# A change to a kernel

A Trainium2 kernel in raw Bass. Each change is traced through the code before it is run; then its result is given, and at the end why.

## The inputs

From the reference program:

~~~python
D_MODEL = 1024
BATCH = 1
SEQ = 512
DEPTH = 2
HEAD_DIM = 64
BLK = 128
NEG = -1e30
RMS_EPS = 1e-6
FOX_HEADS = 8
DIL_HEADS = 8
DIL_BRANCHES = ((128, 1), (512, 4), (2048, 16))
MLA_HEADS = 8
MLA_Q_RANK = 384
MLA_KV_RANK = 256
MLA_NOPE = 64
MLA_ROPE = 32
MLA_V = 64
ROPE_THETA = 10000.0
SWA_Q_HEADS = 8
SWA_KV_HEADS = 2
SWA_WINDOW = 128
N_GROUPS = 4
EXPERTS_PER_GROUP = 8
N_EXPERTS = N_GROUPS * EXPERTS_PER_GROUP
EXPERT_TOPK = 2
D_EXPERT = 256
EVEN_SPLIT = [FOX_HEADS * HEAD_DIM] * 3 + [FOX_HEADS] + [DIL_HEADS * HEAD_DIM] * 3
EVEN_IN = sum(EVEN_SPLIT)
EVEN_MIX = (FOX_HEADS + DIL_HEADS) * HEAD_DIM
ODD_SPLIT = [MLA_Q_RANK, MLA_KV_RANK, MLA_ROPE, SWA_Q_HEADS * HEAD_DIM, SWA_KV_HEADS * HEAD_DIM, SWA_KV_HEADS * HEAD_DIM]
ODD_IN = sum(ODD_SPLIT)
ODD_MIX = MLA_HEADS * MLA_V + SWA_Q_HEADS * HEAD_DIM
N_EVEN = (DEPTH + 1) // 2
N_ODD = DEPTH // 2
kernel_name = "hybrid_fox_dilated_mla_swa_hmoe"
F32 = jnp.float32
_drawn_inputs = setup_inputs
def setup_inputs(seed: int = 0) -> dict:
    key = jax.random.key(seed)
    ks = jax.random.split(key, 24)
    def nrm(k, shape, scale):
        return scale * jax.random.normal(k, shape, F32)
    def gain(k, shape):
        return 1.0 + 0.01 * jax.random.normal(k, shape, F32)
    return {
        "x": nrm(ks[0], (BATCH, SEQ, D_MODEL), 1.0),
        "attn_norm": gain(ks[1], (DEPTH, D_MODEL)),
        "ffn_norm": gain(ks[2], (DEPTH, D_MODEL)),
        "final_norm": gain(ks[3], (D_MODEL,)),
        "e_w_in": nrm(ks[4], (N_EVEN, D_MODEL, EVEN_IN), D_MODEL ** -0.5),
        "e_b_f": jax.random.uniform(ks[5], (N_EVEN, FOX_HEADS), F32, 1.0, 4.0),
        "e_w_out": nrm(ks[6], (N_EVEN, EVEN_MIX, D_MODEL), EVEN_MIX ** -0.5),
        "o_w_in": nrm(ks[7], (N_ODD, D_MODEL, ODD_IN), D_MODEL ** -0.5),
        "o_q_norm": gain(ks[8], (N_ODD, MLA_Q_RANK)),
        "o_kv_norm": gain(ks[9], (N_ODD, MLA_KV_RANK)),
        "o_w_uq": nrm(ks[10], (N_ODD, MLA_Q_RANK, MLA_HEADS * (MLA_NOPE + MLA_ROPE)), MLA_Q_RANK ** -0.5),
        "o_w_ukv": nrm(ks[11], (N_ODD, MLA_KV_RANK, MLA_HEADS * (MLA_NOPE + MLA_V)), MLA_KV_RANK ** -0.5),
        "o_sinks": nrm(ks[12], (N_ODD, SWA_Q_HEADS), 1.0),
        "o_w_out": nrm(ks[13], (N_ODD, ODD_MIX, D_MODEL), ODD_MIX ** -0.5),
        "moe_w_group": nrm(ks[14], (DEPTH, D_MODEL, N_GROUPS), D_MODEL ** -0.5),
        "moe_b_group": nrm(ks[15], (DEPTH, N_GROUPS), 0.01),
        "moe_w_router": nrm(ks[16], (DEPTH, D_MODEL, N_EXPERTS), D_MODEL ** -0.5),
        "moe_b_router": nrm(ks[17], (DEPTH, N_EXPERTS), 0.01),
        "moe_w_gate": nrm(ks[18], (DEPTH, N_GROUPS, EXPERTS_PER_GROUP, D_MODEL, D_EXPERT), D_MODEL ** -0.5),
        "moe_w_up": nrm(ks[19], (DEPTH, N_GROUPS, EXPERTS_PER_GROUP, D_MODEL, D_EXPERT), D_MODEL ** -0.5),
        "moe_w_down": nrm(ks[20], (DEPTH, N_GROUPS, EXPERTS_PER_GROUP, D_EXPERT, D_MODEL), D_EXPERT ** -0.5),
    }
def setup_inputs(seed=0):
    import zlib
    import numpy as np
    out = dict(_drawn_inputs(seed))
    spreads = {}
    factors = {'final_norm': 36.074,
     'o_q_norm': 5.558,
     'o_kv_norm': 4.512,
     'moe_b_group': 3.225,
     'o_sinks': 8.0}
    for name, (base, spread) in spreads.items():
        noise = np.random.default_rng([zlib.crc32(name.encode()), seed]).standard_normal(out[name].shape)
        drawn = base * np.exp(spread * noise) if base else spread * noise
        out[name] = __import__('jax').numpy.asarray(drawn.astype(out[name].dtype))
    for name, factor in factors.items():
        out[name] = (out[name] * factor).astype(out[name].dtype)
    return out
~~~

## The kernel

This version passes the check below. Parts that the changes do not touch are left out, as marked.

~~~python
import concourse.bass as bass
from concourse import mybir
from contextlib import ExitStack
import numpy as np
DM, S, C = 1024, 512, 4
KD = DM // 128
H, HD = 8, 64
NE, DE, SLOTS = 32, 256, 64
QR, KVR, NOPE, ROPE = 384, 256, 64, 32
OOB = 1 << 20
NP = NE // 2
BIG = 1e30
MAXOV = (2 * S - 1) // SLOTS
C_ID, C_TRI, C_ONE, C_IOTA, C_TOK, C_THR, C_EPS, C_RANK = 0, 128, 256, 384, 416, 433, 440, 441
C_SLOT = C_RANK + 128
C_MASKS = C_SLOT + 16
C_CAUSAL, C_DIL, C_SWA, C_END = C_MASKS, C_MASKS + 512, C_MASKS + 1024, C_MASKS + 1280
def shape_constants():
# ... lines 19 to 31 left out
    for k in range(2):
        t[:, C_TOK + 4 * k:C_TOK + 4 * k + 4] = tok
        t[:, C_TOK + 8 + 4 * k:C_TOK + 12 + 4 * k] = 2 * tok + k
        for q in range(2):
            at = C_SLOT + 8 * q + 4 * k
# ... lines 37 to 61 left out
def trunk(nc, x, attn_norm, ffn_norm, final_norm, e_w_in, e_b_f, e_w_out, o_w_in, o_q_norm, o_kv_norm,
# ... lines 63 to 66 left out
    X = mybir.AxisListType.X
# ... lines 68 to 71 left out
    y_dram = [nc.dram_tensor(f"expert_rows{l}", (2 * S, DM), f32, kind="Internal").ap() for l in range(2)]
# ... lines 73 to 79 left out
    fw = H * HD
    FOX0, ZF0, DIL0 = 0, 3 * fw, 3 * fw + H
# ... lines 82 to 88 stand in the diff
    SLOT_W = [("W2", "W3", "W0", "W1", "Q", "oT", "VP", "H"), ("W2", "W3", "W1", "W0", "Q", "oT", "VP", "H")]
    SLOT_D = ("D0", "D1", "D3", "D2", "T1", "T0", "D4")
    def slot_of(e):
# ... lines 92 to 95 left out
        return e % NDOWN if e < 3 * NDOWN else (e - 3 * NDOWN) % 4
    def down_before(e):
# ... lines 98 to 104 stand in the diff
    for lay in range(2):
        OCCUPANTS["Q"].append(("out", 2 * lay))
# ... lines 107 to 116 left out
    FIRST_KEY = {f: [0] * 4 for f in (DIL, FOX, MLA)}
    FIRST_KEY[SWA] = [0, 0, 1, 2]
    MASK = {DIL: (C_DIL, 512), FOX: (C_CAUSAL, 512), MLA: (C_CAUSAL, 512), SWA: (C_SWA, 256)}
# ... lines 120 to 126 left out
    with ctx:
        def sb(name, shape, dt=f32):
            return ctx.enter_context(nc.sbuf_tensor(name, shape, dt))
        def sem(name):
            return ctx.enter_context(nc.semaphore(name))
        h = sb("h", [128, C, DM])
        hnT = sb("hnT", [128, KD, S])
        Q = sb("Q", [128, H, S])
# ... lines 135 to 138 left out
        D = [sb(f"D{i}", [128, 2048]) for i in range(5)]
        P = sb("P", [128, 2, 1280])
        PT = sb("PT", [128, 1280])
        small = sb("small", [128, 552])
# ... lines 143 to 155 left out
        bank = [ctx.enter_context(nc.psum_tensor(f"bank{i}", [128, 512], f32)) for i in range(8)]
# ... lines 157 to 159 left out
        flatQ = Q[:, :, :].rearrange("p h s -> p (h s)")
# ... lines 161 to 176 left out
        gain = P[:, 0, 0:DM]
        eps = cst[:, C_EPS:C_EPS + 1]
        Xg = [flatK[:, DM * i:DM * i + DM] for i in range(3)]
        XT = [PT[:, 768:1280].rearrange("p (k t) -> p k t", k=4),
# ... lines 181 to 187 stand in the diff
        wtab, rtab = small[:, 324:340], small[:, 356:372]
        gidx, sidx = small[:, 388:404].bitcast(i32), small[:, 420:436].bitcast(i32)
        router_gain, rows_gain = small[:, 452:460], small[:, 460:468]
        rec = small[:, 468:500].bitcast(i32)
        slot = small[:, 500:508].bitcast(i32)
        orec = small[:, 508:512].bitcast(i32)
        rT = [PT[:, 768:1280].rearrange("p (k t) -> p k t", k=4), PT[:, 256:768].rearrange("p (k t) -> p k t", k=4)]
        zf_w = D[2][:, 0:64].rearrange("p (k n) -> p k n", k=KD)
        zf = [D[3][0:8, 512 * i:512 * i + 512] for i in range(4)]
# ... lines 197 to 206 left out
        krot_in = P[:, 1, QR + KVR:QR + KVR + 128]
        krot = krot_in.rearrange("p (a c n) -> p a c n", a=2, c=C)
# ... lines 209 to 219 stand in the diff
        rank_hot32 = flatK[:, 3072:4096].rearrange("p (n r) -> p n r", n=2 * C)
        facts = PT[:, 0:256].bitcast(f16).rearrange("p (n q e) -> p n q e", n=2 * C, q=2)
        wfacts = PT[:, 256:768].rearrange("p (n q e) -> p n q e", n=2 * C, q=2)
        def r(at, *dims):
            n = int(np.prod(dims))
            v = flatP[:, at:at + n]
# ... lines 226 to 261 left out
        s_ntA = sem("norm_t_out_act")
        s_ntV = sem("norm_t_out_dve")
# ... lines 264 to 317 left out
        s_hte = sem("hidden_t_out")
# ... lines 319 to 324 stand in the diff
        s_yld = [sem(f"expert_rows_loaded{c}") for c in range(C)]
# ... lines 326 to 328 left out
        s_hot = sem("late_one_hots")
        s_late = sem("late_rows_combined")
        s_yadd = sem("expert_rows_added")
# ... lines 332 to 347 left out
        def _(sp):
# ... lines 349 to 352 left out
            def load_cols(buf, dst, src, c0, width):
                sp.dma_start(dst, src[:, :, c0:c0 + width]).then_inc(s_ld[buf], 48)
# ... lines 355 to 369 left out
            def load_down(lay, e):
                _, down, _, done = expert_slot(lay, e)
                sp.dma_start(down, wd_v[lay][e]).then_inc(done[0], 16)
# ... lines 373 to 398 left out
                load_half(lay, 6, 1)
# ... lines 400 to 406 stand in the diff
                    load_half(lay, 2 * p, 0)
# ... lines 408 to 411 left out
                    for e in DOWNS.get(p, ()):
# ... lines 413 to 415 left out
                for c in range(2):
                    for e in (NE - 2, NE - 1):
                        _, down, _, done = expert_slot(lay, e)
                        half = slice(DM * c, DM * c + DM)
                        sp.dma_start(down[:, half], wd_v[lay][e][:, half]).then_inc((done[0], s_dlast)[c], 16)
            def further_tiles(lay):
                o_ = ov[lay]
                sp.wait_ge(s_ncell, lay + 1)
# ... lines 424 to 430 stand in the diff
                        sp.wait_ge(o_["out"], o + 3)
                        load_expert(lay, ex, GATE_UP["W0"], D[0][:, :], o_["loaded"], o_["down"])
# ... lines 433 to 438 left out
                    for c in range(C):
                        if c:
                            sp.wait_ge(o_["added"], 2 * c)
                        sp.dma_start(W[3][:, 0:2 * DM], rows[128 * c:128 * c + 128, :]).then_inc(o_["rows"], 16)
# ... lines 443 to 447 left out
                  .then_inc((s_half, s_ld["W0"])[half], (16, 48)[half])
# ... lines 449 to 456 stand in the diff
                        load_cols("oT", odd_tile[0], owin_v, 0, 512)
                    sp.dma_start(h[:, c, :], y[128 * c:128 * c + 128, 0:DM]).then_inc(s_yld[c], 16)
                    sp.dma_start(y_in[c], y[128 * c:128 * c + 128, DM:2 * DM]).then_inc(s_yld[c], 16)
            def zero_expert_rows(lay):
                zeros = K[96:128, :, :].rearrange("p h s -> p (h s)").unsqueeze(1).to_broadcast([32, 8, 4096])
                sp.dma_start(y_dram[lay].rearrange("(n p r) d -> p n (r d)", n=8, p=32), zeros).then_inc(s_zero, 16)
# ... lines 463 to 501 left out
              .then_inc(s_lconst, 16)
# ... lines 503 to 509 stand in the diff
            load_down(1, 6)
# ... lines 511 to 529 left out
        def _(pool):
# ... lines 531 to 533 left out
            def then(ins):
                order[0] += 1
                ins.then_inc(s_pl, 1)
# ... lines 537 to 547 left out
            def alibi_rows(kv_heads):
                pool.dma_start(Q[64:66, :, :].rearrange("p h s -> p (h s)"), const_aug[0:2, :]).then_inc(s_aug, 16)
                pool.dma_start(K[64:66, 0:kv_heads, :].rearrange("p h s -> p (h s)"),
                               const_aug[2:4, 0:kv_heads * S]).then_inc(s_aug, 16)
# ... lines 552 to 566 left out
            def scatter(lay, rows, src, idx_col, done):
                pool.indirect_dma_start(out=rows[lay],
                                        out_offset=bass.IndirectOffsetOnAxis(ap=idx_col, axis=0),
                                        in_=src, in_offset=None,
                                        bounds_check=last_result, oob_is_err=False).then_inc(done, 16)
            def expert_rows(lay):
                base = NP * lay
                pool.wait_ge(s_idx, lay + 1)
                pool.wait_ge(s_hst, 64 * (lay + 1))
# ... lines 576 to 586 stand in the diff
                                       .rearrange("a b n -> a (b n)")).then_inc(s_pos, 16)
                load_gain(2 * lay + 2)
            def further_tiles(lay):
                o_ = ov[lay]
# ... lines 591 to 597 stand in the diff
                                   Xg[2].unsqueeze(1).to_broadcast([128, 8, DM])).then_inc(o_["init"], 16)
# ... lines 599 to 604 left out
                    for kc in range(2 * C):
                        pool.indirect_dma_start(out=tab_dram[lay],
                                                out_offset=bass.IndirectOffsetOnAxis(ap=slot[:, kc:kc + 1], axis=0),
                                                in_=rec[:, 4 * kc:4 * kc + 4], in_offset=None,
                                                bounds_check=S * NE - 1, oob_is_err=False).then_inc(o_["table"], 16)
                    pool.wait_ge(o_["table"], 32 * C)
                    hold(3).then_inc(o_["out"], 1)
                    with pool.Fori(0, n_over) as o:
                        pool.wait_ge(o_["own"], o + 1)
# ... lines 614 to 636 left out
            pool.wait_ge(s_yadd, C)
# ... lines 638 to 658 left out
        def _(pe):
# ... lines 660 to 670 left out
            def transpose_normed(c):
                pe.wait_ge(s_hn, c + 1)
                for half in range(2):
                    if c:
                        pe.wait_ge((s_ntA, s_ntV)[half], c)
                    for kk in range(4):
                        k = 4 * half + kk
                        last = nc.tensor.transpose(bank[3 + half][:, 128 * kk:128 * kk + 128],
                                                   hn_row[:, c, 128 * k:128 * k + 128], ident)
# ... lines 680 to 691 stand in the diff
                pe.wait_ge(s_ntA, 4 * (v // 2) + 4)
                pe.wait_ge(s_ntV, 4 * (v // 2) + 4)
# ... lines 694 to 703 left out
            def project_rows(w, ready, c0, width, per_group, chunks=range(C)):
                pe.wait_ge(*ready)
                for c in chunks:
                    if c % per_group == 0:
                        b = group_start()
                    at = (c % per_group) * width
# ... lines 710 to 728 left out
            def transposes(f, u):
                g = H * f + u
                pe.wait_ge(s_nrm, 4 * g + 4)
                for j in range(4):
                    if g:
                        pe.wait_ge((s_teA, s_teV)[j % 2], 2 * g - 1 + j // 2)
                    for a, i in enumerate(q_chunks(f, j)):
                        at = p_col(f, i) + 128 * (j - FIRST_KEY[f][i])
# ... lines 737 to 876 left out
            def product(b, tiles, ready):
                for k in range(KD):
                    if k % 4 == 0:
                        ready(k // 4)
                    for a, w in enumerate(tiles):
                        at = slice(64 * a, 64 * a + 64)
                        last = nc.tensor.matmul(bank[b][at, 0:256], XT[k // 4][:, k % 4, at], w[:, 256 * k:256 * k + 256],
                                                start=(k == 0), stop=(k == KD - 1))
                return last
            def hidden_transposes():
                for c in range(2):
# ... lines 888 to 908 stand in the diff
                def rows_to_columns(p):
                    pe.wait_ge(s_g[p % 3], 16 * (GATHERS[p % 3] * lay + p // 3 + 1))
                    for half in range(2):
                        transpose_rows(Xg[p % 3], half).then_inc(s_xt, 1)
                def pair_slots(p):
                    return [expert_slot(lay, e) for e in (2 * p, 2 * p + 1)]
                def gates(p):
                    pair = pair_slots(p)
                    for slot in pair:
                        pe.wait_ge(*slot[2])
                    product(2, [slot[0][0] for slot in pair], lambda half: pe.wait_ge(s_xte, 2 * (base + p) + half + 1))\
                        .then_inc(s_gate, 1)
                def ups(p):
                    pair = pair_slots(p)
                    pe.wait_ge(*ups_landed(lay, p))
                    product(3, [slot[0][1] for slot in pair], lambda half: None).then_inc(s_gu, 1)
                def downs_ready(p):
                    pe.wait_ge(s_hte, base + p + 1)
# ... lines 927 to 968 stand in the diff
                            last = nc.tensor.matmul(bank[late_bank[c][half]][:, :], ident,
                                                    y_in[c][:, 512 * half:512 * half + 512], start=False, stop=True)
                    last.then_inc(s_late, 1)
            def further_tiles(lay):
                o_ = ov[lay]
# ... lines 974 to 980 stand in the diff
                        for half in range(2):
                            transpose_rows(Xg[2], half).then_inc(o_["xt"], 1)
# ... lines 983 to 986 left out
                        pe.wait_ge(o_["hid"], o + 1)
# ... lines 988 to 995 stand in the diff
            norm_ready(0)
# ... lines 997 to 1014 left out
            def latent_rows(c):
                if c == 0:
                    pe.wait_ge(s_yadd, 2)
# ... lines 1018 to 1026 stand in the diff
            latent_rows(2)
            latent_rows(3)
# ... lines 1029 to 1077 left out
        def _(act):
            order = [0]
            group = [0]
            def then(ins):
                order[0] += 1
                ins.then_inc(s_av, 1)
# ... lines 1084 to 1093 left out
            def root(v, c):
                act.wait_ge(s_sq, 4 * v + c + 1)
                nc.scalar.activation(rstd[:, c:c + 1], ssq[:, c:c + 1], ACT.Sqrt, scale=1.0 / DM, bias=eps[:, 0:1])\
# ... lines 1097 to 1100 left out
            def norm(v):
                nc.scalar.activation(warm[:, v // 2:v // 2 + 1], eps[0:1, 0:1], ACT.Sqrt)
                for c in range(C):
# ... lines 1104 to 1112 stand in the diff
                    norm_out(3)
                if v == 2:
                    norm_out_second(3)
            def roots_for_router(lay):
                def rows_t_out(c):
                    act.wait_ge(s_rta, 4 * lay + c + 1)
                    nc.scalar.activation(rT[0], bank[3][:, :].rearrange("p (k t) -> p k t", k=4), ACT.Copy)\
# ... lines 1120 to 1127 left out
            def norm_out(c):
                act.wait_ge(s_nt, 2 * c + 1)
                nc.scalar.activation(hnT[:, 0:4, 128 * c:128 * c + 128],
                                     bank[3][:, :].rearrange("p (k t) -> p k t", k=4), ACT.Copy).then_inc(s_ntA, 1)
# ... lines 1132 to 1138 stand in the diff
                act.wait_ge(s_pj, g + 1)
                group[0] += 1
                return bank[6 + g % 2]
            def features_out(dst, scale, heads):
                for hh in range(0, heads, 2):
                    b = next_group()
                    nc.scalar.activation(dst[0:64, hh, :], b[0:64, :], ACT.Copy, scale=scale).then_inc(s_pjA, 1)
            def rows_out():
                for c in range(C):
                    b = next_group()
                    nc.scalar.activation(V[0:64, c, :], b[0:64, :], ACT.Copy).then_inc(s_pjA, 1)
# ... lines 1150 to 1159 left out
            def probs_out(f, u):
                g = H * f + u
                for j in (0, 2):
# ... lines 1163 to 1166 left out
                    nc.scalar.activation(PTs[u % 2][:, pt_col(f, j):pt_col(f, j) + n], bank[pt_bank[j]][:, 0:n],
                                         ACT.Copy).then_inc(s_teA, 1)
# ... lines 1169 to 1189 left out
            def hidden_out(dst, done):
                nc.scalar.activation(dst, bank[4][:, 0:256], ACT.Copy).then_inc(done, 1)
            def experts(lay):
                base = NP * lay
# ... lines 1194 to 1232 left out
            for c in (0, 2):
                b = next_group()
                nc.scalar.activation(cq_row[0:64, c:c + 2, 512:672],
                                     b[0:64, 0:320].rearrange("p (c n) -> p c n", c=2), ACT.Copy).then_inc(s_pjA, 1)
# ... lines 1237 to 1252 left out
            for c in range(C):
                act.wait_ge(s_lt, 2 * c + 1)
                nc.scalar.activation(hnT[:, 0:4, 128 * c:128 * c + 128],
                                     bank[3][:, :].rearrange("p (k t) -> p k t", k=4), ACT.Copy).then_inc(s_ltA, 1)
# ... lines 1257 to 1271 left out
        def _(dve):
            order = [0]
            group = [0]
            def then(ins):
                order[0] += 1
                ins.then_inc(s_dv, 1)
# ... lines 1278 to 1281 left out
            def norm_chunk(v, c):
                root_inverse(v, c)
                if c == 0:
                    dve.wait_ge(s_gain, 16 * (v // 2 + 1))
                nc.vector.scalar_tensor_tensor(hn_row[:, c, :], h[:, c, :], rstd[:, c:c + 1], gain,
                                               ALU.mult, ALU.mult).then_inc(s_hn, 1)
            def norm_out(c):
                dve.wait_ge(s_nt, 2 * c + 2)
                nc.vector.tensor_copy(hnT[:, 4:8, 128 * c:128 * c + 128],
                                      bank[4][:, :].rearrange("p (k t) -> p k t", k=4)).then_inc(s_ntV, 1)
# ... lines 1292 to 1298 stand in the diff
                group[0] += 1
                return bank[6 + g % 2]
            def features_out(dst, scale, heads):
                for hh in range(1, heads, 2):
                    b = next_group()
                    nc.vector.tensor_scalar(dst[0:64, hh, :], b[64:128, :], scale, None, ALU.mult).then_inc(s_pjV, 1)
# ... lines 1305 to 1308 left out
            def masks(f, u):
# ... lines 1310 to 1312 left out
                at, width = MASK[f]
                for i in range(4):
# ... lines 1315 to 1317 left out
                    nc.vector.tensor_tensor_reduce(
                        out=P[:, u % 2, p_col(f, i):p_col(f, i) + n], in0=bank[b % 3][:, 0:n],
                        in1=cst[:, at + width - n:at + width], scale=1.0, scalar=start,
                        op0=ALU.add, op1=ALU.min, accum_out=nm[:, b % 8:b % 8 + 1]).then_inc(s_msk, 1)
            def normalise(f, u):
# ... lines 1323 to 1328 left out
                for i in range(4):
                    b = 4 * (H * f + u) + i
                    blk = P[:, u % 2, p_col(f, i):p_col(f, i) + LEN[f][i]]
                    nc.vector.tensor_scalar(blk, blk, rden[:, b % 8:b % 8 + 1], None, ALU.mult).then_inc(s_nrm, 1)
# ... lines 1333 to 1355 left out
            def mixer_add(lay):
                def add(half, c):
# ... lines 1358 to 1369 left out
                def choose(c):
# ... lines 1371 to 1387 left out
                    nc.vector.tensor_tensor(ohs[:, c, :], oh[0][:, c, :], oh[1][:, c, :], ALU.add).then_inc(s_oh, 1)
# ... lines 1389 to 1393 left out
                def place(c):
                    dve.wait_ge(s_rank, 4 * lay + c + 1)
                    for k in range(2):
                        ins = nc.vector.tensor_tensor_reduce(out=pick[k], in0=bank[7][:, 32 * c:32 * c + 32],
# ... lines 1398 to 1400 left out
                    for k in range(2):
                        ins = nc.vector.tensor_scalar(rank_hot[:, C * k + c, :], cst[:, C_RANK:C_RANK + 128],
                                                      rpos[k][:, c:c + 1], None, ALU.is_equal)
                    ins.then_inc(s_facts, 1)
# ... lines 1405 to 1421 left out
            def routing(lay):
                dve.wait_ge(s_slots, lay + 1)
                def indices(q, idx, a):
                    rows = slice(64 * a, 64 * a + 64)
                    found = bank[5][rows, NE * q:NE * q + NE].rearrange("p (j a) -> p a j", a=2)[:, a, :]
                    return nc.vector.tensor_scalar(idx[rows, :], found, float(S * (q + 1)), None, ALU.add)
                indices(0, gidx, 0)
                indices(0, gidx, 1).then_inc(s_idx, 1)
# ... lines 1430 to 1436 stand in the diff
                  .then_inc(s_rsub, 1)
                dve.wait_ge(s_rexp, lay + 1)
                then(nc.vector.tensor_reduce(gsum, gexp, X, ALU.add))
                nc.vector.tensor_scalar(esum, ed, 1.0, None, ALU.add)
                then(nc.vector.reciprocal(gw, gsum))
                then(nc.vector.reciprocal(einv, esum))
                then(nc.vector.tensor_tensor(wgt[:, 0, :], einv, gw, ALU.mult))
                then(nc.vector.tensor_tensor(wgt[:, 1, :], wgt[:, 0, :], ed, ALU.mult))
                then(nc.vector.tensor_tensor(wroot, wgt, rstd[:, 0:C].unsqueeze(1).to_broadcast([128, 2, C]), ALU.mult))
# ... lines 1446 to 1449 left out
                for k in range(2):
                    then(nc.vector.tensor_tensor(epick, oh[k], iota.unsqueeze(1).to_broadcast([128, C, NE]), ALU.mult))
                    ins = nc.vector.tensor_reduce(epos[k], epick, X, ALU.add)
                    if k == 0:
                        then(ins)
                ins.then_inc(s_pfree, 1)
            def spread_ranks(lay):
                for k in range(2):
                    ins = nc.vector.tensor_tensor(rank_hot32[:, C * k:C * k + C, :],
                                                  cst[:, C_RANK:C_RANK + 128].unsqueeze(1).to_broadcast([128, C, 128]),
                                                  rpos[k].unsqueeze(2).to_broadcast([128, C, 128]), ALU.is_equal)
                ins.then_inc(s_wf, 1)
            def records(lay):
# ... lines 1463 to 1469 left out
                for k in range(2):
                    ins = nc.vector.scalar_tensor_tensor(rslot[k], rpos[k], float(NE), epos[k], ALU.mult, ALU.add)
# ... lines 1472 to 1499 left out
            def hidden(rows, weight, done):
                nc.vector.scalar_tensor_tensor(hid[rows, :], bank[3][rows, 0:256], weight, sil[rows, :],
                                               ALU.mult, ALU.mult).then_inc(done, 1)
            def rows_in(half, done):
                nc.vector.tensor_tensor(XT[half], bank[half][:, :].rearrange("p (k t) -> p k t", k=4),
                                        rows_gain[:, 4 * half:4 * half + 4].unsqueeze(2).to_broadcast([128, 4, 128]),
                                        ALU.mult).then_inc(done, 1)
            def slot_weights(tab, col):
                for a in range(2):
                    rows = slice(64 * a, 64 * a + 64)
                    found = bank[7][rows, col:col + NE].rearrange("p (j a) -> p a j", a=2)[:, a, :]
# ... lines 1511 to 1525 stand in the diff
                    for half in range(2):
                        dve.wait_ge(s_xt, 2 * (base + p) + half + 1)
# ... lines 1528 to 1530 left out
                for p in range(NP):
# ... lines 1532 to 1534 left out
                        then(slot_weights(wtab, 160))
# ... lines 1536 to 1555 stand in the diff
                with dve.If(n_over > 0):
                    first = slice(0, 64)
                    with dve.Fori(0, n_over) as o:
                        dve.wait_ge(o_["records"], o * 16 + 16)
                        nc.vector.scalar_tensor_tensor(over_own, orec[first, 0:1], 2.0, orec[first, 1:2],
                                                       ALU.mult, ALU.is_equal).then_inc(o_["own"], 1)
                        for half in range(2):
                            dve.wait_ge(o_["xt"], o * 2 + half + 1)
                            rows_in(half, o_["xte"])
# ... lines 1565 to 1572 stand in the diff
                    for c in range(C):
                        dve.wait_ge(s_yld[c], 32 * (lay + 1))
                        dve.wait_ge(o_["rows"], 16 * (c + 1))
                        for k in range(2):
                            nc.vector.tensor_tensor(h[:, c, :], h[:, c, :], W[3][:, DM * k:DM * k + DM], ALU.add)\
                                .then_inc(o_["added"], 1)
                            dve.wait_ge(o_["added"], 2 * c + k + 1)
            def add_expert_rows(lay):
                def add_row(c):
                    dve.wait_ge(s_yld[c], 32 * (lay + 1))
                    then(nc.vector.tensor_tensor(h[:, c, :], h[:, c, :], y_in[c], ALU.add))
                def add_late(c):
                    if c in summed[lay]:
                        dve.wait_ge(s_yld[c], 32 * (lay + 1))
                    dve.wait_ge(s_late, C * lay + c + 1)
                    for half in range(2):
                        part = h[:, c, 512 * half:512 * half + 512]
                        ins = nc.vector.tensor_tensor(part, bank[late_bank[c][half]][:, :], part, ALU.add)
# ... lines 1591 to 1614 stand in the diff
            dve.wait_ge(s_const, 16)
            for c in range(C):
                norm_chunk(0, c)
# ... lines 1618 to 1622 left out
            nc.vector.tensor_scalar(sinks[:, H:2 * H], sinks[:, 0:H], -1.0, None, ALU.mult)
            dve.wait_ge(s_zf, 1)
            nc.vector.tensor_scalar(zf[0], bank[5][0:8, :], bf_sb[:, 0:1], None, ALU.add).then_inc(s_zfv, 1)
            dve.wait_ge(s_zfv, 1)
            nc.vector.scalar_tensor_tensor(zf[1], zf[0], -1.0, zf[0], ALU.mult, ALU.min).then_inc(s_zfv, 1)
            dve.wait_ge(s_zfa, 1)
            nc.vector.scalar_tensor_tensor(zf[0], zf[0], 0.0, zf[1], ALU.min, ALU.subtract).then_inc(s_zfv, 1)
            dve.wait_ge(s_zfv, 3)
            then(nc.vector.memset(zf[1], 0.0))
            nc.vector.tensor_tensor_scan(zf[2], zf[0], zf[1], 0.0, ALU.add, ALU.add).then_inc(s_zfv, 1)
            dve.wait_ge(s_zfv, 4)
            nc.vector.tensor_scalar(zf[3], zf[2], -1.0, None, ALU.mult).then_inc(s_zfv, 1)
# ... lines 1635 to 1717 left out
~~~

## The check

Each version is built for the chip and then run in the instruction-level simulator with its race detector on. The run must end, and the outputs must be finite and agree with the reference within bounds. A version can fail by a data race, a semaphore race, a deadlock, NaN or inf, wrong values, a read of memory that it has not written, or a refusal by the build. The simulator fills memory that was never written with NaN and refuses most reads of bytes that still belong to an earlier tile. The race detector takes semaphore waits and drains, with what follows from them, as order. Queue order serves between TensorE's matmuls and transposes, except in the row-tile case below; on another engine it does not order a compute instruction's write after an earlier compute instruction's read, whatever the distance. It also counts as data races, when nothing orders them, two engines on one PSUM bank and 32-partition quadrant, reads included; two matmuls from different row tiles of one tiling mode into one bank and quadrant; and two Pool instructions in which different Q7 cores both read or both write the same 16 partitions, the cores being counted from each operand's start partition. A wait on an engine's compute instruction covers its earlier compute instructions. Most reads of SBUF or PSUM bytes last written under another tensor's name are refused, padding included.

## Change 1, to the kernel above

~~~diff
--- before.py
+++ after.py
@@ -82,7 +82,6 @@
     EVEN_COLS = [DIL0, DIL0 + fw, DIL0 + 2 * fw, FOX0, FOX0 + fw, FOX0 + 2 * fw]
     QS0 = QR + KVR + ROPE
     KS0 = QS0 + fw
-    LATE = (NP - 2, NP - 1)
     SCATTERED = NP - 2
     GATHERS = [len(range(i, NP, 3)) for i in range(3)]
     NSLOT, NDOWN = 8, 7
@@ -98,7 +97,7 @@
         return [x for x in range(e) if down_of(x) == down_of(e)][-1]
     DOWNS = {p: (2 * p - 3, 2 * p - 2) for p in range(5, 11)}
     DOWNS[11] = (19, 20, 21)
-    DOWNS.update({p: (2 * p - 2, 2 * p - 1) for p in range(12, NP)})
+    DOWNS.update({12: (22, 23), 13: (24, 25), 14: (26, 27, 28, 29)})
     OCCUPANTS = {b: [] for b in ("W0", "W1", "W2", "W3", "Q", "K", "oT", "D0", "D1", "D2", "D3", "D4", "T0", "T1", "VP", "H", "W0b")}
     for n in range(6):
         OCCUPANTS[f"W{n % 4}"].append(("even", n))
@@ -181,7 +180,7 @@
               cst[:, C_DIL:C_DIL + 512].rearrange("p (k t) -> p k t", k=4)]
         sil, hid, hT = PT[:, 0:256], PT[:, 256:512], PT[:, 512:768]
         Y = flatK[:, 3 * DM:4 * DM]
-        late_y = {NP - 2: Xg[1], NP - 1: Y}
+        result = [Y] * (NP - 2) + [Xg[1], Y]
         over_hT = flatV[:, 1024:1280]
         wr = small[:, 0:288].rearrange("p (k n) -> p k n", k=KD)
         rbias = small[:, 288:324]
@@ -209,11 +208,11 @@
         y_in = [BUF["T1"][:, 0:DM], BUF["T1"][:, DM:2 * DM], BUF["D4"][:, 0:DM], BUF["D4"][:, DM:2 * DM]]
         own = small[:, 516:532]
         over_own = small[0:64, 548:549]
-        late_tok = small[:, 514:516]
+        late_tok = small[:, 514:515]
         token_row = flatQ[:, 0:512]
-        late_hot = flatQ[:, 3072:4096].rearrange("p (j t) -> p j t", j=2)
+        late_hot = flatQ[:, 3584:4096]
         late_bank = [(0, 1), (7, 6), (2, 3), (4, 5)]
-        summed = [(1, 2), (1,)]
+        summed = [(), (1, 2)]
         tab_init = Xg[2][:, 0:512].bitcast(i32)
         f16 = mybir.dt.float16
         rank_hot = P[:, 0, 0:512].bitcast(f16).rearrange("p (n r) -> p n r", n=2 * C)
@@ -319,6 +318,7 @@
         s_y = sem("down_done")
         s_ye = sem("down_out")
         s_sc = sem("rows_scattered")
+        s_sc14 = sem("rows_of_pair_14_scattered")
         ov = [{n: sem(f"further{l}_{n}") for n in
                ("loaded", "records", "own", "gathered", "xt", "xte", "gate", "gu", "sil", "hid", "ht", "hte",
                 "y", "ye", "down", "scattered", "out", "init", "table", "rows", "added")} for l in range(2)]
@@ -400,7 +400,7 @@
             def experts(lay):
                 base = NP * lay
                 def down_free(e):
-                    sp.wait_ge(s_y, base + down_before(e) // 2 + 1)
+                    sp.wait_ge(s_y, 2 * (base + down_before(e) // 2 + 1))
                 for p in range(NSLOT // 2, NP):
                     free = base + slot_before(2 * p) // 2 + 1
                     sp.wait_ge(s_gate, free)
@@ -424,7 +424,7 @@
                 n_over = sp.value_load(ncells[0:1, 0:1], min_val=0, max_val=MAXOV)
                 with sp.If(n_over > 0):
                     sp.wait_ge(s_gu, NP * (lay + 1))
-                    sp.wait_ge(s_y, NP * lay + NP - 1)
+                    sp.wait_ge(s_y, 2 * (NP * lay + NP - 1))
                     with sp.Fori(0, n_over) as o:
                         ex = sp.value_load(ncells[0:1, bass.ds(o + 1, 1)], min_val=0, max_val=NE - 1)
                         rk = sp.value_load(ncells[0:1, bass.ds(o + (1 + MAXOV), 1)], min_val=1, max_val=7)
@@ -449,8 +449,9 @@
             sp.dma_start(cst[:, C_MASKS:C_END], const_table[:, C_MASKS:C_END]).then_inc(s_masks, 16)
             def load_expert_rows(lay):
                 sp.wait_ge(s_sc, 16 * SCATTERED * (lay + 1))
+                sp.wait_ge(s_sc14, 16 * (lay + 1))
                 sp.wait_ge(s_gu, NP * lay + 12)
-                sp.wait_ge(s_y, NP * lay + 11)
+                sp.wait_ge(s_y, 2 * (NP * lay + 11))
                 y = y_dram[lay].rearrange("(s f) d -> s (f d)", f=2)
                 for c in range(C):
                     if lay == 0 and c == 3:
@@ -503,7 +504,7 @@
             sp.dma_start(qkv_gain[:, QR:QR + KVR], o_kv_norm[0:1, :].partition_broadcast(128)
                          .rearrange("a b n -> a (b n)")).then_inc(s_lconst, 16)
             sp.dma_start(krot_in, const_krot).then_inc(s_lconst, 16)
-            sp.wait_ge(s_y, NP)
+            sp.wait_ge(s_y, 2 * NP)
             for e in (0, 1, 2):
                 load_down(1, e)
             sp.wait_ge(s_yadd, C)
@@ -576,11 +577,11 @@
                 for p in range(3):
                     gather(lay, Xg[p], gidx[:, p:p + 1], s_g[p])
                 pool.wait_ge(s_zero, 32)
-                for p in range(SCATTERED):
-                    pool.wait_ge(s_ye, base + p + 1)
+                for p in range(NP - 1):
+                    pool.wait_ge(s_ye, 2 * (base + p + 1))
                     if p + 3 < NP:
                         gather(lay, Xg[p % 3], gidx[:, p + 3:p + 4], s_g[p % 3])
-                    scatter(lay, y_dram, Y, sidx[:, p:p + 1], s_sc)
+                    scatter(lay, y_dram, result[p], sidx[:, p:p + 1], s_sc if p < SCATTERED else s_sc14)
                     if p == 10:
                         pool.wait_ge(s_gu, base + 11)
                         pool.dma_start(token_row, const_aug[3:4, 0:S].partition_broadcast(128)
@@ -591,7 +592,7 @@
                 pool.wait_ge(s_ncell, lay + 1)
                 n_over = pool.value_load(ncells[0:1, 0:1], min_val=0, max_val=MAXOV)
                 with pool.If(n_over > 0):
-                    pool.wait_ge(s_ye, NP * lay + NP - 1)
+                    pool.wait_ge(s_ye, 2 * (NP * lay + NP - 1))
                     nc.gpsimd.memset(Xg[2], 0.0).then_inc(o_["out"], 1)
                     pool.wait_ge(o_["out"], 1)
                     pool.dma_start(over_dram[lay].rearrange("(n p) d -> p n d", p=128),
@@ -680,12 +681,14 @@
                     last.then_inc(s_nt, 1)
             def transpose_second(c):
                 pe.wait_ge(s_hn, C + c + 1)
+                if c == 1:
+                    pe.wait_ge(s_yadd, 3)
                 for half in range(2):
-                    if c:
-                        pe.wait_ge((s_ntA, s_ntV)[half], C + c)
+                    if c >= 2:
+                        pe.wait_ge((s_ntA, s_ntV)[half], C + c - 1)
                     for kk in range(4):
                         k = 4 * half + kk
-                        last = nc.tensor.transpose(bank[half][:, 128 * kk:128 * kk + 128],
+                        last = nc.tensor.transpose(bank[2 * (c % 2) + half][:, 128 * kk:128 * kk + 128],
                                                    hn_row[:, c, 128 * k:128 * k + 128], ident)
                     last.then_inc(s_nt, 1)
             def norm_ready(v):
@@ -888,21 +891,20 @@
                     last = nc.tensor.transpose(bank[4][:, 128 * c:128 * c + 128],
                                                hid.rearrange("p (x c) -> p c x", c=2)[:, c, :], ident)
                 return last
-            def down(c, hT, tiles):
+            def down_part(c, half, hT, tiles):
+                for a, d in enumerate(tiles):
+                    at = slice(64 * a, 64 * a + 64)
+                    col = DM * c + 512 * half
+                    last = nc.tensor.matmul(bank[5 + half][at, :], hT[:, 128 * c + 64 * a:128 * c + 64 * a + 64],
+                                            d[:, col:col + 512], start=(c == 0), stop=(c == 1))
+                return last
+            def late_product(lay, c):
+                pe.wait_ge(s_hot, lay + 1)
                 for half in range(2):
-                    for a, d in enumerate(tiles):
-                        at = slice(64 * a, 64 * a + 64)
-                        col = DM * c + 512 * half
-                        last = nc.tensor.matmul(bank[5 + half][at, :], hT[:, 128 * c + 64 * a:128 * c + 64 * a + 64],
-                                                d[:, col:col + 512], start=(c == 0), stop=(c == 1))
-                return last
-            def late_product(lay, p, c):
-                pe.wait_ge(s_hot, lay + 1)
-                pe.wait_ge(s_ye, NP * lay + p + 1)
-                for half in range(2):
-                    last = nc.tensor.matmul(bank[late_bank[c][half]][:, :], late_hot[:, p - LATE[0], 128 * c:128 * c + 128],
-                                            late_y[p][:, 512 * half:512 * half + 512], start=(p == LATE[0]),
-                                            stop=(p == LATE[1] and c not in summed[lay]))
+                    pe.wait_ge(s_ye, 2 * (NP * lay + NP - 1) + half + 1)
+                    last = nc.tensor.matmul(bank[late_bank[c][half]][:, :], late_hot[:, 128 * c:128 * c + 128],
+                                            result[NP - 1][:, 512 * half:512 * half + 512], start=True,
+                                            stop=c not in summed[lay])
                 return last
             def experts(lay):
                 base = NP * lay
@@ -927,42 +929,45 @@
                     for slot in pair_slots(p):
                         pe.wait_ge(*slot[3])
                     if base + p:
-                        pe.wait_ge(s_ye, base + p)
+                        pe.wait_ge(s_ye, 2 * (base + p))
                 def finish(p):
                     downs_ready(p)
                     tiles = [slot[1] for slot in pair_slots(p)]
-                    down(0, hT, tiles)
-                    down(1, hT, tiles).then_inc(s_y, 1)
+                    for half in range(2):
+                        down_part(0, half, hT, tiles)
+                        down_part(1, half, hT, tiles).then_inc(s_y, 1)
                 rows_to_columns(0)
                 for p in range(NP):
                     gates(p)
                     if p == 0:
                         weights_to_slots(lay)
                     ups(p)
-                    if p:
+                    if 0 < p < NP - 1:
                         finish(p - 1)
-                    else:
+                    if p == 0:
                         rows_to_columns(1)
                     pe.wait_ge(s_hid, base + p + 1)
                     hidden_transposes().then_inc(s_ht, 1)
                     if 0 < p < NP - 1:
                         rows_to_columns(p + 1)
+                    if p == NP - 2:
+                        finish(p)
             def last_pair(lay):
                 tiles = [expert_slot(lay, e) for e in (NE - 2, NE - 1)]
                 pe.wait_ge(s_hte, NP * (lay + 1))
                 for slot in tiles:
                     pe.wait_ge(*slot[3])
-                pe.wait_ge(s_ye, NP * lay + NP - 1)
-                down(0, hT, [slot[1] for slot in tiles])
+                pe.wait_ge(s_ye, 2 * (NP * lay + NP - 1))
+                downs = [slot[1] for slot in tiles]
+                for half in range(2):
+                    down_part(0, half, hT, downs)
                 pe.wait_ge(s_dlast, 32 * (lay + 1))
-                down(1, hT, [slot[1] for slot in tiles]).then_inc(s_y, 1)
-                late_product(lay, LATE[0], 0)
-                late_product(lay, LATE[0], 2)
+                for half in range(2):
+                    down_part(1, half, hT, downs).then_inc(s_y, 1)
                 for c in range(C):
-                    if c % 2:
-                        pe.wait_ge(s_ye, NP * (lay + 1))
-                        late_product(lay, LATE[0], c)
-                    last = late_product(lay, LATE[1], c)
+                    if c == 3 and lay == 0:
+                        transpose_second(0)
+                    last = late_product(lay, c)
                     if c in summed[lay]:
                         pe.wait_ge(s_yld[c], 32 * (lay + 1))
                         for half in range(2):
@@ -974,7 +979,7 @@
                 pe.wait_ge(s_ncell, lay + 1)
                 n_over = pe.value_load(ncells[0:1, 0:1], min_val=0, max_val=MAXOV)
                 with pe.If(n_over > 0):
-                    pe.wait_ge(s_ye, NP * lay + NP - 1)
+                    pe.wait_ge(s_ye, 2 * (NP * lay + NP - 1))
                     pe.wait_ge(s_hte, NP * (lay + 1))
                     with pe.Fori(0, n_over) as o:
                         pe.wait_ge(o_["gathered"], o * 16 + 16)
@@ -988,8 +993,9 @@
                         hidden_transposes().then_inc(o_["ht"], 1)
                         pe.wait_ge(o_["hte"], o + 1)
                         pe.wait_ge(o_["down"], o * 16 + 16)
-                        down(0, over_hT, [D[0]])
-                        down(1, over_hT, [D[0]]).then_inc(o_["y"], 1)
+                        for half in range(2):
+                            down_part(0, half, over_hT, [D[0]])
+                            down_part(1, half, over_hT, [D[0]]).then_inc(o_["y"], 1)
                     pe.wait_ge(o_["ye"], n_over * 2)
             for c in range(C):
                 transpose_normed(c)
@@ -1018,9 +1024,8 @@
                 pe.wait_ge(s_ntA, 4 + c + 1)
                 pe.wait_ge(s_ntV, 4 + c + 1)
                 project_rows(*odd_cols(0, "oT"), 0, 512, 1, [c])
-            transpose_second(0)
+            latent_rows(0)
             transpose_second(1)
-            latent_rows(0)
             transpose_second(2)
             latent_rows(1)
             transpose_second(3)
@@ -1104,9 +1109,10 @@
                     mean_root(v, c)
                     if v == 0 and c >= 2:
                         norm_out(c - 2)
-                    if v == 2 and c in (1, 2):
-                        norm_out_second(c - 1)
+                    if v == 2 and c == 0:
+                        norm_out_second(0)
                     if v == 2 and c == 2:
+                        norm_out_second(1)
                         norm_out_second(2)
                 if v == 0:
                     norm_out(2)
@@ -1132,7 +1138,7 @@
             def norm_out_second(c):
                 act.wait_ge(s_nt, 2 * C + 2 * c + 1)
                 nc.scalar.activation(hnT[:, 0:4, 128 * c:128 * c + 128],
-                                     bank[0][:, :].rearrange("p (k t) -> p k t", k=4), ACT.Copy)\
+                                     bank[2 * (c % 2)][:, :].rearrange("p (k t) -> p k t", k=4), ACT.Copy)\
                   .then_inc(s_ntA, 1)
             def next_group():
                 g = group[0]
@@ -1292,7 +1298,7 @@
             def norm_out_second(c):
                 dve.wait_ge(s_nt, 2 * C + 2 * c + 2)
                 nc.vector.tensor_copy(hnT[:, 4:8, 128 * c:128 * c + 128],
-                                      bank[1][:, :].rearrange("p (k t) -> p k t", k=4)).then_inc(s_ntV, 1)
+                                      bank[2 * (c % 2) + 1][:, :].rearrange("p (k t) -> p k t", k=4)).then_inc(s_ntV, 1)
             def next_group():
                 g = group[0]
                 dve.wait_ge(s_pj, g + 1)
@@ -1430,7 +1436,7 @@
                 indices(1, sidx, 0)
                 then(indices(1, sidx, 1))
                 nc.vector.scalar_tensor_tensor(own, gidx, 2.0, sidx, ALU.mult, ALU.is_equal)
-                nc.vector.tensor_scalar(late_tok, gidx[:, LATE[0]:NP], -float(S), None, ALU.add)
+                nc.vector.tensor_scalar(late_tok, gidx[:, NP - 1:NP], -float(S), None, ALU.add)
                 glog, best = lg[:, :, 0:4], [escan[k][:, :, NE - 1] for k in range(2)]
                 nc.vector.tensor_tensor(ed, best[1], best[0], ALU.subtract)
                 nc.vector.tensor_tensor(gexp, glog, gscan[:, :, 3:4].to_broadcast([128, C, 4]), ALU.subtract)\
@@ -1511,15 +1517,14 @@
                     ins = nc.vector.tensor_copy(tab[rows, :], found)
                 return ins
             def finish(lay, p):
-                dve.wait_ge(s_y, NP * lay + p + 1)
-                dst = late_y.get(p, Y)
+                dst = result[p]
                 if dst is Y and SCATTERED * lay + p:
-                    dve.wait_ge(s_sc, 16 * (SCATTERED * lay + min(p, SCATTERED)))
+                    dve.wait_ge(s_sc, 16 * (SCATTERED * lay + min(p, NP - 2)))
                 for half in range(2):
                     at = slice(512 * half, 512 * half + 512)
-                    ins = nc.vector.scalar_tensor_tensor(dst[:, at], Xg[p % 3][:, at], own[:, p:p + 1], bank[5 + half][:, :],
-                                                         ALU.mult, ALU.add)
-                ins.then_inc(s_ye, 1)
+                    dve.wait_ge(s_y, 2 * (NP * lay + p) + half + 1)
+                    nc.vector.scalar_tensor_tensor(dst[:, at], Xg[p % 3][:, at], own[:, p:p + 1], bank[5 + half][:, :],
+                                                   ALU.mult, ALU.add).then_inc(s_ye, 1)
             def experts(lay):
                 base = NP * lay
                 def columns_out(p):
@@ -1536,20 +1541,20 @@
                     dve.wait_ge(s_sil, base + p + 1)
                     dve.wait_ge(s_gu, base + p + 1)
                     hidden(slice(0, 128), wtab[:, p:p + 1], s_hid)
-                    if p:
+                    if 0 < p < NP - 1:
                         finish(lay, p - 1)
                     if p + 1 < NP:
                         columns_out(p + 1)
+                    if p == NP - 2:
+                        finish(lay, p)
                     if p == 1:
                         records(lay)
                     if 1 <= p <= 4:
                         list_further_tiles(lay, p - 1)
                     if p == 13:
                         dve.wait_ge(s_pos, 16 * (lay + 1))
-                        for j in range(2):
-                            ins = nc.vector.tensor_scalar(late_hot[:, j, :], token_row, late_tok[:, j:j + 1],
-                                                          float(S // 2), ALU.subtract, ALU.is_equal)
-                        ins.then_inc(s_hot, 1)
+                        nc.vector.tensor_scalar(late_hot, token_row, late_tok, float(S // 2), ALU.subtract, ALU.is_equal)\
+                          .then_inc(s_hot, 1)
             def further_tiles(lay):
                 o_ = ov[lay]
                 n_over = dve.value_load(ncells[0:1, 0:1], min_val=0, max_val=MAXOV)
@@ -1565,8 +1570,8 @@
                         dve.wait_ge(o_["sil"], o + 1)
                         dve.wait_ge(o_["gu"], o + 1)
                         hidden(first, orec.bitcast(f32)[first, 2:3], o_["hid"])
-                        dve.wait_ge(o_["y"], o + 1)
                         for half in range(2):
+                            dve.wait_ge(o_["y"], o * 2 + half + 1)
                             part = Xg[2][first, 512 * half:512 * half + 512]
                             nc.vector.scalar_tensor_tensor(part, part, over_own, bank[5 + half][first, :],
                                                            ALU.mult, ALU.add).then_inc(o_["ye"], 1)
@@ -1591,24 +1596,27 @@
                     ins.then_inc(s_yadd, 1)
                 add_row(0)
                 add_late(0)
-                add_late(1)
-                norm_chunk(2 * lay + 2, 0)
                 if lay == 0:
+                    add_row(1)
+                    norm_chunk(2, 0)
+                    add_late(1)
                     norm_out_second(0)
+                    add_row(2)
                     norm_chunk(2, 1)
                     add_late(2)
+                    norm_chunk(2, 2)
                     norm_out_second(1)
-                    norm_chunk(2, 2)
                     add_row(3)
+                    add_late(3)
                     norm_out_second(2)
-                    add_late(3)
                     norm_chunk(2, 3)
                     norm_out_second(3)
                 else:
-                    add_row(2)
+                    norm_chunk(4, 0)
+                    add_late(1)
+                    add_row(3)
+                    norm_chunk(4, 1)
                     add_late(2)
-                    norm_chunk(4, 1)
-                    add_row(3)
                     add_late(3)
                     norm_chunk(4, 2)
                     norm_chunk(4, 3)
~~~

### Trace

1. Hunks in order.
- `LATE` is removed. `DOWNS` moves 28, 29 from trip 15 to trip 14.
- `result` sends pairs 0–13 and 15 to `Y` and pair 14 to `Xg[1]`.
- `late_tok` shrinks to one column and `late_hot` to `flatQ[:, 3584:4096]`. `summed` becomes `[(), (1, 2)]`.
- `s_sc14` is new. `s_y` and `s_ye` count two per pair, and SP and Pool thresholds double. Pool scatters pair 14 as well.
- `transpose_second` alternates banks 0,1 and 2,3.
- `down_part` goes half by half. `late_product` handles pair 15 only. `finish(14)` moves ahead of trip 15.
- `last_pair` gains `transpose_second(0)`. Overflow `o_["y"]` counts two per trip. `latent_rows(0)` moves up.
- ACT/DVE `norm_out_second` follow the new banks. DVE reorders `add_expert_rows`.

2. Counts of `s_y` and `s_ye`. PE adds one per half, two per pair. DVE waits `2 * (NP * lay + p) + half + 1`: pair 0 gives 1, 2; pair 7 gives 15, 16; pair 15 gives 31, 32; layer 1 pair 0 gives 33, 34. DVE adds one `s_ye` per half. PE's `downs_ready(p)` waits `2 * (base + p)`, so both halves of the previous pair have left banks 5 and 6 before either is restarted. While DVE reads bank 5, PE writes bank 6: different banks.

3. Accumulation. In `last_pair` both `c == 0` halves run before both `c == 1` halves. Does one start clear another group? The groups sit in banks 5 and 6, and `a` selects partitions 0–63 or 64–127. The Trainium skill's PSUM page clears bits per bank and written quadrant, so no group loses its bits.

4. SP at trip 14. Down 26 follows 22 (pair 11), 27 follows 23, 28 follows 24 and 29 follows 25 (pair 12). The largest wait is 2*13 = 26. Pair 12 finishes on PE in trip 13, whose gates SP loaded in its own trip 13 and whose downs 24, 25 were loaded there too. Gates 30, 31 come after that wait and are not needed for it. No cycle appears.

5. PE and DVE at trips 14 and 15.
- PE 14: gates, ups, `finish(13)`, hidden transposes, `rows_to_columns(15)`, `finish(14)`.
- DVE 14: `hidden`, `finish(13)`, `columns_out(15)`, `finish(14)`.
- `columns_out(15)` needs only the transposes PE issued before `finish(14)`. `finish(14)` needs `s_hte`, which ACT gives after `s_ht`. Trip 15 finishes nothing, since `0 < p < NP - 1` excludes it. Each pair is finished once on PE.
- `hT` for pair 15 is written after `hidden_transposes` of 15, which follows `finish(14)` on PE.

6. Pair 14's result in `Xg[1]`. `finish(13)` on DVE reads that buffer (13 % 3 = 1), and queue order does not order the later DVE write. `finish(14)` first waits for `s_y` 29. PE reached that count after `pe.wait_ge(s_ye, 2 * (base + p))` = 28, which covers `finish(13)`. PE's transposes of pair 13 also precede it. The last gather into `Xg[1]` is pair 13's. The overwrite is ordered.

7. The new scatter. Pool waits `s_ye` 30 and reads `Xg[1]` by DMA. Who overwrites it later? SP waits `s_sc14` before loading expert rows, DVE waits `s_yld`, and `s_yadd` follows; layer 1's gathers wait for `s_idx`, downstream of those adds. The DRAM rows are likewise read only after `s_sc` 224 and `s_sc14` 16. `finish(15)` reuses `Y` after `s_sc` 16*14, exactly the 14 scatters counted there.

8. Values. Pair 14's rows now arrive through `y`, and pair 15's through the one-hot. `late_tok` uses column 15 with the same offset. In layer 0 all four chunks get `add_row`; in layer 1 DVE adds 0 and 3 while PE adds 1 and 2 through the identity matmul with `start=False`. `stop=c not in summed[lay]` matches. No row is added twice or missed.

9. Banks of the late products. c = 0 writes bank 0 after `s_ye` 31 and bank 1 after 32. c = 1 reaches bank 6 only once 32 is known, so `finish(15)` has read it. Bank 5 (c = 3) is likewise clear. Gates, ups and hidden transposes in 2, 3, 4 were read before `s_hte`.

10. `transpose_second`.
- c = 0 writes banks 0, 1. DVE's `add_late(0)` read them; `s_hn` 5 is raised by `norm_chunk(2, 0)` after it.
- c = 1 writes banks 2, 3, read by `add_late(2)`; `pe.wait_ge(s_yadd, 3)` covers that.
- c = 2 waits for `s_ntA`/`s_ntV` 5, chunk 0's copies. c = 3 waits for 6, chunk 1's copies.
- `bank[2 * (c % 2)]` and its `+ 1` on ACT and DVE match the producer.
- `latent_rows(0)` uses bank 6 or 7 after `s_yadd` 2, past `add_late(1)`.

11. Does layer 0 deadlock?
- DVE: row 0, late 0, row 1, norm 0, late 1, out 0 (`s_nt` 10).
- PE has given `s_late` 1–3 before `transpose_second(0)`, which needs only norm 0. PE then gives `s_late` 4 and waits for both copies of chunk 0.
- ACT: root 0, out 0, root 1, root 2, out 1, out 2, root 3. Root 2 needs late 2, which DVE reaches after norm 1, needing only root 1.
- PE's `s_yadd` 3 is met there too. DVE's out 1 needs `transpose_second(1)`, already free. Out 2 needs `s_hn` 7, given by norm 2. Norm 3 needs root 3, after ACT's out 2 at `s_nt` 13. Everything advances.

12. Layer 1: norm 0 precedes late 1, and needs only chunk 0's add. PE's row sums wait `s_yld`, whose loads need pair 14's scatter and not `last_pair`. No cycle.

13. `hn_row`'s backing is not printed. The late products' remaining sources are `late_hot` and `Y`. Chunk 0 is now normalised after `s_late` 1 rather than 2; whether it overlaps either cannot be settled. The last chunk follows `s_late` 4.

14. Overflow tiles: PE raises `y` by two per trip and DVE waits `o * 2 + half + 1`: 1, 2, then 3, 4. The next trip's downs wait for `hte`, which follows DVE's `hid`, issued after the earlier reads of banks 5 and 6 on DVE. Left-out lines could hold another `s_y` reader; none is visible.

15. Weighing: no fault stands. The riskiest new access is pair 14's DMA read of `Xg[1]` under a later overwrite, closed by `sp.wait_ge(s_sc14, 16 * (lay + 1))`; next is `transpose_second(1)` on banks 2 and 3, closed by `pe.wait_ge(s_yadd, 3)`. The forecast is that the version passes.

Verdict before the run: it passes the check (chance of passing: 85 in 100).

### Result

The version passed the check. It also gave the right result on a Trainium2 chip.

## Why change 1 passed

A near version failed with a semaphore race:

~~~text
SemaphoreRace: DVE (I-6993) waits for semaphore $198 rows_scattered >= 224, which can be met by Pool (I-714) (incremented it to 224) and also by Pool (I-716) (incremented it to 240): on hardware the wait may pass after either.
~~~

From that version to this one:

~~~diff
--- before.py
+++ after.py
@@ -83,5 +83,5 @@
     QS0 = QR + KVR + ROPE
     KS0 = QS0 + fw
-    SCATTERED = NP - 1
+    SCATTERED = NP - 2
     GATHERS = [len(range(i, NP, 3)) for i in range(3)]
     NSLOT, NDOWN = 8, 7
@@ -319,4 +319,5 @@
         s_ye = sem("down_out")
         s_sc = sem("rows_scattered")
+        s_sc14 = sem("rows_of_pair_14_scattered")
         ov = [{n: sem(f"further{l}_{n}") for n in
                ("loaded", "records", "own", "gathered", "xt", "xte", "gate", "gu", "sil", "hid", "ht", "hte",
@@ -449,4 +450,5 @@
             def load_expert_rows(lay):
                 sp.wait_ge(s_sc, 16 * SCATTERED * (lay + 1))
+                sp.wait_ge(s_sc14, 16 * (lay + 1))
                 sp.wait_ge(s_gu, NP * lay + 12)
                 sp.wait_ge(s_y, 2 * (NP * lay + 11))
@@ -576,9 +578,9 @@
                     gather(lay, Xg[p], gidx[:, p:p + 1], s_g[p])
                 pool.wait_ge(s_zero, 32)
-                for p in range(SCATTERED):
+                for p in range(NP - 1):
                     pool.wait_ge(s_ye, 2 * (base + p + 1))
                     if p + 3 < NP:
                         gather(lay, Xg[p % 3], gidx[:, p + 3:p + 4], s_g[p % 3])
-                    scatter(lay, y_dram, result[p], sidx[:, p:p + 1], s_sc)
+                    scatter(lay, y_dram, result[p], sidx[:, p:p + 1], s_sc if p < SCATTERED else s_sc14)
                     if p == 10:
                         pool.wait_ge(s_gu, base + 11)
~~~

The most fragile spot is DVE's `finish` for pair 15, which reuses `Y` after `dve.wait_ge(s_sc, 16 * (SCATTERED * lay + min(p, NP - 2)))`: 16 * 14 = 224 in layer 0. That wait must mean that the scatters of pairs 0 to 13, all reading `Y`, have landed.

Pool now also scatters pair 14, from `Xg[1]`, and nothing orders that scatter's increment after DVE's wait or after the increments that the wait counts. `s_sc if p < SCATTERED else s_sc14`, with `SCATTERED = NP - 2`, sends its increment elsewhere, so within layer 0 only 14 scatters raise `s_sc` and 224 is its last value.

In the near version `SCATTERED = NP - 1` and every scatter raised `s_sc`. Its message names the result: `rows_scattered >= 224` could be met by Pool I-714 (to 224) or I-716 (to 240), the latter pair 14's scatter, the fifteenth (240 = 16 * 15). The message fits the rule: an increment that a wait did not count, but that can help to meet it, is a semaphore race when it is ordered neither after the wait nor after the increments that the wait counted. The DMA page gives the hardware ground: two DMAs in flight on one semaphore can fill each other's count, since their engines finish independently.

The split would leave pair 14's rows unawaited, so `sp.wait_ge(s_sc14, 16 * (lay + 1))` is added before SP reads the rows.

The trace in hindsight. The forecast was right. Step 7 decided it: it counted `s_sc` 16*14 as "exactly the 14 scatters counted there" and named SP's `s_sc14` wait. It did not say that pair 14's increment on `s_sc` would have let 224 be met early; step 15 credits `s_sc14` only with guarding the `Xg[1]` overwrite.

Step 14's order holds: PE waits `o_["hid"]` before the hidden transposes and the downs, and by the check's rule a wait on an engine's compute instruction covers its earlier compute instructions, so DVE's reads of banks 5 and 6 in the trip before are covered.

Step 13's doubt about `hn_row` rested on unprinted lines; the pass settles it for the simulator's check.

To carry over. When a DMA is added to a stream whose semaphore another engine already waits on, check whether its increment can meet an existing threshold before the counted DMAs have landed. If it goes to its own semaphore, check that each reader of its data waits on that one too.
